# A change to a kernel

A Trainium2 kernel in raw Bass. Each change is traced through the code before it is run; then its result is given, and at the end why.

## The inputs

From the reference program:

~~~python
D_MODEL = 1024
BATCH = 1
SEQ = 1024
DEPTH = 1
ATTN_Q_HEADS = 8
ATTN_KV_HEADS = 2
HEAD_DIM = 64
ATTN_WIDTH = ATTN_Q_HEADS * HEAD_DIM
KV_WIDTH = ATTN_KV_HEADS * HEAD_DIM
WINDOW = 128
ATTN_BLOCK = 128
N_REL_BUCKETS = 32
REL_MAX_DISTANCE = 128
SSM_HEADS = 8
SSM_HEAD_DIM = 64
SSM_WIDTH = SSM_HEADS * SSM_HEAD_DIM
SSM_STATE = 128
SSM_GROUPS = 2
SSM_BC = SSM_GROUPS * SSM_STATE
SSM_CONV = 4
SSM_CHUNK = 256
MIX_WIDTH = ATTN_WIDTH + SSM_WIDTH
IN_SPLITS = (ATTN_WIDTH, KV_WIDTH, KV_WIDTH, SSM_WIDTH, SSM_WIDTH, SSM_BC, SSM_BC, SSM_HEADS)
IN_PROJ_WIDTH = sum(IN_SPLITS)
D_FF = 2816
FFN_CONV = 3
NORM_EPS = 1e-6
N_MOD = 6
kernel_name = "hymba_swa_sink_ssd_convffn_adaln"
_drawn_inputs = setup_inputs
def setup_inputs(seed: int = 0) -> dict:
    key = jax.random.key(seed)
    ks = iter(jax.random.split(key, 32))
    f32 = jnp.float32
    nrm = lambda shape, scale: jax.random.normal(next(ks), shape, f32) * scale
    gain = lambda shape: 1.0 + nrm(shape, 0.05)
    x = nrm((BATCH, SEQ, D_MODEL), 1.0)
    c = nrm((BATCH, D_MODEL), 1.0)
    rel_bias = nrm((N_REL_BUCKETS, ATTN_Q_HEADS), 0.5)
    w_ada = nrm((DEPTH, D_MODEL, N_MOD * D_MODEL), D_MODEL ** -0.5)
    b_ada = nrm((DEPTH, N_MOD * D_MODEL), 0.02)
    pre_mix_w = gain((DEPTH, D_MODEL))
    w_in = nrm((DEPTH, D_MODEL, IN_PROJ_WIDTH), D_MODEL ** -0.5)
    attn_sinks = nrm((DEPTH, ATTN_Q_HEADS), 0.5)
    ssm_conv_w = nrm((DEPTH, SSM_CONV, SSM_WIDTH + 2 * SSM_BC), SSM_CONV ** -0.5)
    ssm_conv_b = nrm((DEPTH, SSM_WIDTH + 2 * SSM_BC), 0.02)
    dt0 = jnp.exp(jax.random.uniform(next(ks), (DEPTH, SSM_HEADS), f32,
                                     math.log(1e-3), math.log(1e-1)))
    ssm_dt_bias = dt0 + jnp.log(-jnp.expm1(-dt0))
    ssm_a_log = jnp.log(jax.random.uniform(next(ks), (DEPTH, SSM_HEADS), f32, 1.0, 16.0))
    ssm_d = gain((DEPTH, SSM_HEADS))
    ssm_norm_w = gain((DEPTH, SSM_WIDTH))
    w_out = nrm((DEPTH, MIX_WIDTH, D_MODEL), MIX_WIDTH ** -0.5)
    post_mix_w = gain((DEPTH, D_MODEL))
    pre_ffn_w = gain((DEPTH, D_MODEL))
    w_up = nrm((DEPTH, D_MODEL, 2 * D_FF), D_MODEL ** -0.5)
    ffn_conv_w = nrm((DEPTH, FFN_CONV, 2 * D_FF), FFN_CONV ** -0.5)
    ffn_conv_b = nrm((DEPTH, 2 * D_FF), 0.02)
    w_down = nrm((DEPTH, D_FF, D_MODEL), D_FF ** -0.5)
    post_ffn_w = gain((DEPTH, D_MODEL))
    return {"x": x, "c": c, "rel_bias": rel_bias, "w_ada": w_ada, "b_ada": b_ada,
            "pre_mix_w": pre_mix_w, "w_in": w_in, "attn_sinks": attn_sinks,
            "ssm_conv_w": ssm_conv_w, "ssm_conv_b": ssm_conv_b, "ssm_dt_bias": ssm_dt_bias,
            "ssm_a_log": ssm_a_log, "ssm_d": ssm_d, "ssm_norm_w": ssm_norm_w,
            "w_out": w_out, "post_mix_w": post_mix_w, "pre_ffn_w": pre_ffn_w,
            "w_up": w_up, "ffn_conv_w": ffn_conv_w, "ffn_conv_b": ffn_conv_b,
            "w_down": w_down, "post_ffn_w": post_ffn_w}
def setup_inputs(seed=0):
    import zlib
    import numpy as np
    out = dict(_drawn_inputs(seed))
    spreads = {}
    factors = {'attn_sinks': 8.0,
     'ssm_conv_b': 6.025,
     'ssm_d': 7.838,
     'ssm_norm_w': 2.685,
     'ffn_conv_b': 5.793}
    for name, (base, spread) in spreads.items():
        noise = np.random.default_rng([zlib.crc32(name.encode()), seed]).standard_normal(out[name].shape)
        drawn = base * np.exp(spread * noise) if base else spread * noise
        out[name] = __import__('jax').numpy.asarray(drawn.astype(out[name].dtype))
    for name, factor in factors.items():
        out[name] = (out[name] * factor).astype(out[name].dtype)
    return out
~~~

## The kernel

This version passes the check below. Parts that the changes do not touch are left out, as marked.

~~~python
import math
from contextlib import ExitStack
import numpy as np
import concourse.bass as bass
from concourse import mybir
D = 1024
T = 1024
P = 128
KT = D // P
NB = T // P
H = 8
HD = 64
NPAIR = H // 2
GROUPS = 2
FF = 2816
FT = FF // P
NBUCKET = 32
# ... lines 18 to 27 stand in the diff
SLOT = [14, 15, 16, 17, 18, 19, 20, 21, 0, 1, 2, 3, 8, 9, None, 4, 5, 6, 7]
CONV = [8, 9, 10, 11, 12, 13, 6, 7]
# ... lines 30 to 40 left out
def shape_constants():
    i = np.arange(P)
    squares = np.concatenate([
# ... lines 44 to 55 left out
def hybrid_layer_kernel(nc, x, c, rel_bias, w_ada, b_ada, pre_mix_w, w_in, attn_sinks, ssm_conv_w,
# ... lines 57 to 64 left out
    x2, out2 = x[0], out[0]
    w_in2, w_out2, w_up2, w_down2, w_ada2 = w_in[0], w_out[0], w_up[0], w_down[0], w_ada[0]
# ... lines 67 to 72 stand in the diff
            return ctx.enter_context(nc.sbuf_tensor(name, shape, dt))
        def sem(name):
            return ctx.enter_context(nc.semaphore(name))
        with nc.sbuf_tensor("big", [P, FT, T], f32) as big:
            pass
        sb("below_tokens", [P, 8, T])
        b21_lo = sb("b21_lo", [P, 2, T], f32r)
# ... lines 80 to 85 stand in the diff
        w_hi = sb("w_hi", [P, 2, T], f32r)
        w_lo = sb("w_lo", [P, 2, T], f32r)
        with nc.sbuf_tensor("scratch", [P, 4 * T], f32) as scratch:
            pass
        s34_w = sb("s34_w", [P, 2, T], f32r)
        sb("above_s34", [P, 2, T])
        gate_rows = sb("gate_rows", [P, 2, D])
# ... lines 93 to 99 left out
        st = sb("st", [P, 128])
# ... lines 101 to 104 left out
        ps = ctx.enter_context(nc.psum_tensor("ps", [P, 8 * 512], f32))
        def bank(b, n=1):
            return ps[:, b * 512:(b + n) * 512]
        def ring(t, u):
            return t[:, u % 2, :]
        def flat(tiles):
            return tiles.rearrange("p a b -> p (a b)")
# ... lines 112 to 115 left out
        def x_in(b):
            return (raw if b % 4 < 2 else gate_rows)[:, b % 2, :]
# ... lines 118 to 148 left out
        ext_sb = scratch[0:H, 2960:2960 + EXT]
        raw_late = flat(big[:, 4:6, :])
        c_gate, c_val, f_new, gate_t = (big[:, n, :] for n in range(4))
        s12_first, s34_first = big[:, 19, :], big[:, 18, :]
# ... lines 153 to 159 stand in the diff
        b21_op = (four_tiles(tok[:, 8:10, :]), four_tiles(b21_lo[:, :, :]))
        t3_op = (four_tiles(tok[:, 0:2, :]), four_tiles(tok[:, 6:8, :]))
        t1_op, t2_op, t4_op, b22_op = (
            (four_tiles(a_hi[:, 2 * n:2 * n + 2, :]), four_tiles(a_lo[:, 2 * n:2 * n + 2, :])) for n in range(4))
# ... lines 164 to 173 left out
        TOKEN_SPLITS = [("b11", 0), ("b11", 1), ("b21", 0), ("b21", 1), ("t1", EARLY), ("t2", EARLY), ("t4", EARLY),
# ... lines 175 to 192 left out
                    "s34": weight_sum(p)[1]}[kind]
# ... lines 194 to 203 stand in the diff
        def dt_slot(v):
            return dtv[:, v, :] if v <= CD else dt_tmp[:, v - T2, :]
        esk = [st[:, 64:72], st[:, 72:80]]
# ... lines 207 to 217 left out
        def x1T_bank(b):
# ... lines 219 to 225 stand in the diff
        s_bd, s_bw = sem("bias_vectors_stored"), sem("bias_windows_loaded")
        s_xr = [sem(f"x_reloaded{i}") for i in range(2)]
        s_x1 = [sem(f"x1_stored{i}") for i in range(2)]
        s_x1l = sem("x1_reloaded")
        s_out = [sem(f"out_stored{i}") for i in range(2)]
# ... lines 231 to 239 left out
        s_whi, s_wlo, s_wu = sem("w_hi_ready"), sem("w_lo_ready"), sem("w_unit_used")
# ... lines 241 to 272 left out
        s_uh, s_ul = sem("up_weights_hi"), sem("up_weights_lo")
# ... lines 274 to 291 stand in the diff
        @block.sync
        def _(sp):
# ... lines 294 to 300 stand in the diff
                for half in range(2):
                    js = slice(half * KT // 2, (half + 1) * KT // 2)
# ... lines 303 to 307 left out
            sp.dma_start(sq[:, :], squares[:, 0:3 * P]).then_inc(s_const, 16)
            sp.dma_start(flip, squares[:, 3 * P:]).then_inc(s_const, 16)
# ... lines 310 to 341 left out
            def load_in(n):
                dst = ring(raw, n).rearrange("p (k n) -> p k n", k=KT)
# ... lines 344 to 366 left out
            def load_xr(b):
                sp.dma_start(xr[:, b % 2, :], x2[b * P:(b + 1) * P, :]).then_inc(s_xr[b % 2], 16)
            def load_out(k, done):
                sp.dma_start(w_out_at(k), w_out2[k * P:(k + 1) * P, :]).then_inc(done, 16)
            for k in range(2):
                sp.wait_ge(s_wlo, U_OUT + k - 1)
# ... lines 373 to 376 left out
            for k in range(6, KT):
                sp.wait_ge(s_wlo, U_OUT + k - 5)
                load_out(k, s_w[(U_OUT + k) % 2])
# ... lines 380 to 389 stand in the diff
                    sp.dma_start(dst, w_up2[:, bass.ds(p * P + half * FF, P)].rearrange("(k p) n -> p k n", p=P))\
                        .then_inc(s_uw[par], 16)
            def store_f(p):
                sp.wait_ge(s_f, p + 1)
                sp.dma_start(f_d[bass.ds(p * P, P), :], f_new).then_inc(s_fst, 16)
            sp.wait_ge(s_wlo, U_OUT + KT)
            load_pair(0, 0)
            for b in range(NB):
                sp.wait_ge(s_mx, b + 1)
                sp.dma_start(x1_d[b * P:(b + 1) * P, :], xr[:, b % 2, :]).then_inc(s_x1[b % 2], 16)
# ... lines 400 to 402 left out
                    load_xr(b + 2)
# ... lines 404 to 415 stand in the diff
            pair_traffic(0, 1)
# ... lines 417 to 455 stand in the diff
        def _(pool):
# ... lines 457 to 460 left out
            def link(ins):
                chain[0] += 1
                ins.then_inc(s_pc, 1)
                pool.wait_ge(s_pc, chain[0])
            def rstd(dst, src, width, done):
                link(pool.tensor_scalar(src, src, 1.0 / width, EPS, ALU.mult, ALU.add))
                power = minus_half if src.shape[1] == 1 else minus_half.to_broadcast(list(src.shape))
                pool.tensor_tensor(dst, src, power, ALU.pow).then_inc(done, 1)
# ... lines 469 to 479 left out
            for e in range(2):
                src = bass.AP(bias_d.tensor, 4 * e * EXT, [[1, P], [EXT, NPAIR], [1, 2 * P]])
# ... lines 482 to 514 left out
            for i in range(NB + 2):
# ... lines 516 to 526 left out
                if i == 3:
                    weight_sums(0, 0, first=True)
            weight_sums(1, 1)
            with pool.Fori(1, FT // 2) as i:
# ... lines 531 to 537 stand in the diff
        def _(act):
# ... lines 539 to 541 left out
            def link(ins):
                chain[0] += 1
# ... lines 544 to 550 stand in the diff
            def x_evacuate(b):
                act.wait_ge(s_xT, b + 1)
                act.activation(xnT[:, :, b * P:(b + 1) * P],
                               bank(2 * (b % 3), 2).rearrange("p (k t) -> p k t", k=KT), ACT.Copy).then_inc(s_xe, 1)
# ... lines 555 to 563 stand in the diff
                x_squares(b)
# ... lines 565 to 573 left out
            def h_hi(k):
                act.wait_ge(s_hA if k % 2 else s_h, k // 2 + 1)
                act.activation(a_hi[:, k, :], xnT[:, k, :], ACT.Copy).then_inc(s_hhi, 1)
# ... lines 577 to 585 left out
            def evacuate(n):
                act.wait_ge(s_wu, n + 1)
                src = bank(2 * (n % 2), 2)
# ... lines 589 to 785 left out
            def copy_product(p, par, n, first=False):
                bk = 4 * par + (3, 1, 3, 3)[n]
                act.wait_ge(s_up, p * PRODUCTS + (1, 3, 4, 7)[n])
                if not first:
                    act.wait_ge(s_ad, (p - 1) * 4 + (1, 4, 2, 3)[n])
                act.activation(snap[:, n, :], bank(bk), ACT.Copy).then_inc(s_cp, 1)
# ... lines 792 to 822 left out
            act.wait_ge(s_bl, TOKEN_SPLITS.index(("t1", LATE)) + 1)
# ... lines 824 to 826 left out
            token_hi(14)
# ... lines 828 to 836 stand in the diff
            def up_pair(p, par, second=False, before=None):
                copy_product(p - 1, 1 - par, 3, first=second)
                weight_hi(p, par, "s34")
                gelu(p - 1)
                copy_product(p, par, 0)
                val_first_tap(p - 1, first=second)
                copy_product(p, par, 1)
                if before is None:
                    weight_hi(p + 1, 1 - par, "a1")
                else:
                    before(0)
                copy_product(p, par, 2)
                if before is None:
                    weight_hi(p + 1, 1 - par, "s12")
                    weight_hi(p + 1, 1 - par, "a22")
# ... lines 852 to 876 stand in the diff
                    up_pair(i * 2 + par, par)
# ... lines 878 to 925 stand in the diff
            def link(ins):
                chain[0] += 1
                ins.then_inc(s_dv, 1)
                dve.wait_ge(s_dv, chain[0])
            def normalise(b):
                dve.wait_ge(s_rs, b + 1)
                dve.tensor_scalar(x_in(b), x_in(b), st[:, 8 + b:9 + b], None, ALU.mult).then_inc(s_xn, 1)
            def sum_chunk(n):
# ... lines 934 to 936 left out
                part = acc[:, n * 512:(n + 1) * 512]
                link(dve.tensor_scalar(part, chunk[n % 2][:, 0, :], ca[:, 1, 0:1], None, ALU.mult))
                for j in range(1, KT):
                    if j == KT // 2:
                        dve.wait_ge(s_ada[n % 2][1], 16 * (n // 2 + 1))
                    ins = dve.scalar_tensor_tensor(out=part, in0=chunk[n % 2][:, j, :], scalar=ca[:, 1, j:j + 1],
# ... lines 943 to 975 left out
            def split_lo(u, du=0):
                dve.wait_ge(s_whi, du + (u + 1))
                dve.tensor_tensor(ring(w_lo, u), ring(raw, u), ring(w_hi, u).bitcast(f32), ALU.subtract)\
                    .then_inc(s_wlo, 1)
# ... lines 980 to 1295 left out
            def assemble(p, par, n):
                bk, dst, last = ((0, c_gate[:, 0:512], 2), (1, c_gate[:, 512:1024], 6), (2, c_val[:, 0:512], 7),
# ... lines 1298 to 1302 left out
            def up_taps(p, val):
                dst, src = (f_new, c_val) if val else (gate_t, c_gate)
                dve.wait_ge(s_u0, p * 2 + (1 + val))
                dve.scalar_tensor_tensor(out=dst[:, 1:], in0=src[:, 0:T - 1], scalar=column(C_FFN + 44 + FT * val, p),
                                         in1=dst[:, 1:], op0=ALU.mult, op1=ALU.add).then_inc(s_uc, 1)
                dve.wait_ge(s_uc, p * 2 + (1 + val))
                dve.scalar_tensor_tensor(out=dst[:, 2:], in0=src[:, 0:T - 2], scalar=column(C_FFN + FT * val, p),
                                         in1=dst[:, 2:], op0=ALU.mult, op1=ALU.add).then_inc(s_u1, 1)
            def up_gate(p):
                dve.wait_ge(s_ge, p + 1)
                dve.wait_ge(s_u1, p * 2 + 2)
                dve.tensor_tensor(f_new, f_new, gate_t, ALU.mult).then_inc(s_f, 1)
            def finish_pair(p, par, between=None):
                up_taps(p, 0)
                assemble(p, par, 2)
                assemble(p, par, 3)
                if between is not None:
                    between()
                up_taps(p, 1)
                up_gate(p)
# ... lines 1323 to 1395 stand in the diff
            def x_transpose(b):
# ... lines 1397 to 1412 left out
            def sum_columns(n, col):
                pe.wait_ge(s_acc, n + 1)
                for f in range(4):
                    src = n * 512 + f * P
# ... lines 1417 to 1434 left out
            def split_products(outs, lhs_of, rhs_of, first, last):
                for p, (a, b) in enumerate(((0, 0), (0, 1), (1, 0))):
                    for j, out in enumerate(outs):
                        mm = pe.matmul(out, lhs_of[a], rhs_of(b, j), start=first and p == 0, stop=last and p == 2)
                return mm
# ... lines 1440 to 1720 left out
            def first_products(p, par):
                y, x_bank = 4 * par, 4 * par + 3
                first = isinstance(p, int) and p == 0
# ... lines 1724 to 1734 left out
            def other_products(p, par):
# ... lines 1736 to 1743 left out
                pe.wait_ge(s_ul, p * 4 + 3)
                product(v, a22_op, t4_op, True)
                tokens_ready(p, "b22")
                pe.wait_ge(s_ul, p * 4 + 4)
# ... lines 1748 to 1757 left out
            with pe.Fori(1, FT // 2) as i:
# ... lines 1759 to 1815 stand in the diff
def kernel(**inputs):
# ... lines 1817 to 1829 left out
~~~

## The check

Each version is built for the chip and then run in the instruction-level simulator with its race detector on. The run must end, and the outputs must be finite and agree with the reference within bounds. A version can fail by a data race, a semaphore race, a deadlock, NaN or inf, wrong values, a read of memory that it has not written, or a refusal by the build. The simulator fills memory that was never written with NaN and refuses most reads of bytes that still belong to an earlier tile.

## Change 1, to the kernel above

~~~diff
--- before.py
+++ after.py
@@ -18,10 +18,12 @@
 EXT = 3 * P
 EPS = 1e-6
 NEG = -1e30
-U_IN, U_DT, U_OUT, U_DOWN = 0, 14, 19, 27
-U_END = 49
+U_IN, U_DT, U_OUT = 0, 14, 19
 PRODUCTS = 7
-DOWN_UNITS = FT // 2
+KH = FT // 2
+DOWN_STEPS = PRODUCTS * KH
+DOWN_RING = 4
+F_SEMS = 6
 SSM_W = H * HD
 Q, K, V, CC, XS, BB, Z = 0, 4, 5, 6, 8, 12, 15
 COLUMN = [0, 1, 2, 3, 4, 5, 16, 17, 6, 7, 8, 9, 14, 15, 18, 10, 11, 12, 13]
@@ -67,6 +69,7 @@
     bias_d = nc.dram_tensor("bias_by_distance", (H, EXT), f32).ap()
     x1_d = nc.dram_tensor("residual_after_mixer", (T, D), f32).ap()
     f_d = nc.dram_tensor("ffn_hidden", (FF, T), f32).ap()
+    t_d = nc.dram_tensor("down_weight_sums", (FF, D), f32).ap()
     ctx = ExitStack()
     with ctx:
         def sb(name, shape, dt=f32):
@@ -80,6 +83,8 @@
         a22_w = sb("a22_w", [P, 2, 512], f32r)
         sb("between_tokens", [P, T])
         tok = sb("tok", [P, 10, T], f32r)
+        with nc.sbuf_tensor("spare", [P, 2 * KT, T], f32) as spare:
+            pass
         a_hi = sb("a_hi", [P, KT, T], f32r)
         a_lo = sb("a_lo", [P, KT, T], f32r)
         raw = sb("raw", [P, 2, T])
@@ -153,7 +158,9 @@
         s12, s34 = gate_rows[:, 0, :], big[:, 11, :]
         t1_sum = scratch[:, 2048:4096].rearrange("p (k t) -> p k t", k=4)
         snap = scratch[:, 2048:4096].rearrange("p (s t) -> p s t", s=4)
-        f_ring = big[:, 14:18, :]
+        down_low, down_high = big[:, 6, :], big[:, 7, :]
+        F_PLACE = (14, 15, 16, 17, 6, 7, 20, 21, 8, 9, 11, 4, 5, 10, 12, 13, 18, 19, 0, 1, 3, 2)
+        J1, J2, J5, J6, J3, J7, J4 = range(PRODUCTS)
         def four_tiles(tiles):
             return flat(tiles).rearrange("p (k t) -> p k t", k=4)
         b11_op = (four_tiles(tok[:, 2:4, :]), four_tiles(tok[:, 4:6, :]))
@@ -194,10 +201,29 @@
         def weight_dst(kind):
             return {"a1": (w_hi[:, 1, :], w_lo[:, 1, :]), "s12": (w_hi[:, 0, :], w_lo[:, 0, :]),
                     "a22": a22_op, "s34": (s34_w[:, 0, :], s34_w[:, 1, :])}[kind]
-        half0 = scratch[:, 0:4096].rearrange("p (b n) -> p b n", b=NB)
         junk_d = normw[:, :]
         def x1_again(b):
-            return (a_hi if b < 4 else a_lo)[:, 4 + b % 4, :].bitcast(f32)
+            if b < 4:
+                return spare[:, (6, 7, 14, 15)[b], :]
+            return scratch[:, (b - 4) * T:(b - 3) * T]
+        def f_tile(k):
+            return big[:, F_PLACE[k], :]
+        def down_lhs(s):
+            j, k = divmod(s, KH)
+            return {J1: f_tile(k)[:, 0:512], J2: f_tile(KH + k)[:, 0:512], J5: f_tile(k)[:, 512:1024],
+                    J6: f_tile(k)[:, 512:1024], J3: f_tile(KH + k)[:, 0:512], J7: f_tile(k)[:, 512:1024],
+                    J4: f_tile(KH + k)[:, 512:1024]}[j]
+        def half_of(t, n):
+            return t[:, n // 2, (n % 2) * 512:(n % 2 + 1) * 512]
+        def down_rhs(s):
+            return half_of(raw, s % DOWN_RING)
+        def lhs_op(s):
+            return half_of(a_hi, s % DOWN_RING), half_of(a_lo, s % DOWN_RING)
+        def rhs_op(s):
+            n = (s + 2) % DOWN_RING
+            return half_of(w_hi, n), half_of(w_lo, n)
+        c11, c12, c22, c21 = (flat(spare[:, n:n + 2, :]).rearrange("p (t n) -> p t n", t=4) for n in (2, 4, 10, 12))
+        gated21 = flat(big[:, 14:16, :]).rearrange("p (t n) -> p t n", t=4)
         SINK, DTB, EA, DD, NM, DEN, DEN_ODD, REC = range(8)
         DT, ADT, FS, TE, CD, T2, T3, T4 = range(8)
         minus_half = st[:, 62:63]
@@ -219,7 +245,7 @@
             return 2 if b < NB - 2 else b - 2
         s_const = sem("c_and_constants_loaded")
         s_small, s_late = sem("early_vectors_loaded"), sem("late_vectors_loaded")
-        s_x = [sem(f"x_block_loaded{i}") for i in range(NB)]
+        s_x = [sem(f"x_block_loaded{i}") for i in range(4)]
         s_ada = [[sem(f"ada_chunk_loaded{i}_half{j}") for j in range(2)] for i in range(2)]
         s_w = [sem(f"w_unit_loaded{i}") for i in range(2)]
         s_wm = [sem(f"middle_w_out_loaded{i}") for i in range(2)]
@@ -274,18 +300,17 @@
         s_up, s_cp, s_ad = sem("up_product_done"), sem("up_product_copied"), sem("up_block_assembled")
         s_u0, s_uc, s_u1 = sem("up_first_tap"), sem("up_second_tap"), sem("up_taps_done")
         s_ge, s_f, s_fst = sem("gelu_done"), sem("f_ready"), sem("f_stored")
-        s_fr = [sem(f"f_reloaded{i}") for i in range(4)]
-        s_fh, s_fl, s_fu = sem("f_hi_ready"), sem("f_lo_ready"), sem("f_first_tile_used")
-        s_dn, s_d0 = sem("down_bank_done"), sem("down_half0_evacuated")
-        s_hq, s_hg = sem("down_half0_squares"), sem("down_half0_gated")
+        s_tw, s_ts, s_tst = sem("down_rows_loaded"), sem("down_weight_sums_made"), sem("down_weight_sums_stored")
+        s_fr = [sem(f"f_reloaded{i}") for i in range(F_SEMS)]
+        s_dw = [sem(f"down_rhs_loaded{i}") for i in range(DOWN_RING)]
+        s_rh, s_rl = sem("down_rhs_hi"), sem("down_rhs_lo")
+        s_lh, s_ll, s_ls = sem("down_lhs_hi"), sem("down_lhs_lo"), sem("down_lhs_summed")
+        s_dp, s_dt = sem("down_step_done"), sem("down_tile_done")
+        s_dc, s_da = sem("down_product_copied"), sem("down_block_assembled")
         s_dq, s_dr, s_do = sem("down_squares"), sem("down_rstd"), sem("out_rows_ready")
+        s_dg = sem("down_rows_gated")
         s_dv, s_ac = sem("dve_chain"), sem("act_chain")
         block = ctx.enter_context(nc.Block())
-        def bank_done(eng, s, half, b, u):
-            if b < NB - 1:
-                eng.wait_ge(s, (NB - 1) * half + b + 1)
-            else:
-                eng.wait_ge(s_wu, u + 1)
         def loaded(u):
             return 16 * (u // 2 + 1 + min(2, u // 2 + 1) - (u > U_DT and u % 2 == U_DT % 2)
                          - 2 * (u >= U_OUT + 6))
@@ -294,7 +319,7 @@
             def load_x(b):
                 if b >= 4:
                     sp.wait_ge(s_xT, b - 3)
-                sp.dma_start(x_in(b), x2[b * P:(b + 1) * P, :]).then_inc(s_x[b], 16)
+                sp.dma_start(x_in(b), x2[b * P:(b + 1) * P, :]).then_inc(s_x[b % 4], 16)
             def load_chunk(n):
                 if n >= 2:
                     sp.wait_ge(s_acc, n - 1)
@@ -380,10 +405,6 @@
             sp.wait_ge(s_wlo, U_OUT + 4)
             load_xr(0)
             load_xr(1)
-            def load_rows(u, w, half, k0):
-                sp.dma_start(ring(raw, u).rearrange("p (k n) -> p k n", k=2),
-                             w[bass.ds(k0 * P, 2 * P), half * 512:(half + 1) * 512]
-                             .rearrange("(k p) n -> p k n", p=P)).then_inc(s_w[u % 2], 16)
             def load_pair(p, par):
                 for half in range(2):
                     dst = raw_pair(par)[:, half * T:(half + 1) * T].rearrange("p (k n) -> p k n", k=KT)
@@ -404,12 +425,25 @@
             sp.wait_ge(s_t3, 2)
             sp.wait_ge(s_bl, TOKEN_SPLITS.index(("t3", EARLY)))
             load_pair(1, 1)
+            def load_sums(k):
+                if not isinstance(k, int) or k > 0:
+                    sp.wait_ge(s_tst, k * 32)
+                sp.dma_start(down_low, w_down2[bass.ds(k * P, P), :]).then_inc(s_tw, 16)
+                sp.dma_start(down_high, w_down2[bass.ds(k * P + KH * P, P), :]).then_inc(s_tw, 16)
+            def store_sums(k):
+                sp.wait_ge(s_ts, k * 4 + 4)
+                sp.dma_start(t_d[bass.ds(k * P, P), :], down_low).then_inc(s_tst, 16)
+                sp.dma_start(t_d[bass.ds(k * P + KH * P, P), :], down_high).then_inc(s_tst, 16)
             def pair_traffic(i, par, first=False, last=False):
                 p = i * 2 + par
                 if not last:
                     sp.wait_ge(s_ul, p * 4 + 3)
                     sp.wait_ge(s_us, p * 2 + 2)
                     load_pair(p + 2, par)
+                if par == 0 and not first:
+                    store_sums(i - 1)
+                if par == 1 and not last:
+                    load_sums(i)
                 if not first:
                     store_f(p - 1)
             pair_traffic(0, 0, first=True)
@@ -417,39 +451,63 @@
             with sp.Fori(1, FT // 2 - 1) as i:
                 for par in range(2):
                     pair_traffic(i, par)
-            def load_f(q):
-                k = q % FT
-                if q >= 4:
-                    sp.wait_ge(s_fl, q - 3)
-                elif q == 0:
-                    sp.wait_ge(s_up, PRODUCTS * (FT - 1) + 1)
-                if q < FT:
-                    sp.wait_ge(s_fst, 16 * (k + 1))
-                sp.dma_start(f_ring[:, q % 4, :], f_d[k * P:(k + 1) * P, :]).then_inc(s_fr[q % 4], 16)
+            def load_rhs(s):
+                j, k = divmod(s, KH)
+                table, high, half = {J1: (w_down2, 0, 0), J2: (w_down2, 1, 0), J5: (t_d, 0, 0), J6: (t_d, 1, 1),
+                                     J3: (w_down2, 1, 1), J7: (t_d, 0, 1), J4: (t_d, 1, 0)}[j]
+                row = (high * KH + k) * P
+                if s >= DOWN_RING:
+                    sp.wait_ge(s_rl, s - DOWN_RING + 1)
+                sp.dma_start(down_rhs(s), table[row:row + P, half * 512:(half + 1) * 512])\
+                    .then_inc(s_dw[s % DOWN_RING], 16)
+            def load_f(k):
+                if k >= F_SEMS:
+                    sp.wait_ge(s_fr[k % F_SEMS], 16 * (k // F_SEMS))
+                sp.dma_start(f_tile(k), f_d[k * P:(k + 1) * P, :]).then_inc(s_fr[k % F_SEMS], 16)
+            p = FT - 1
             pair_traffic(FT // 2 - 1, 0, last=True)
+            load_sums(KH - 1)
             sp.wait_ge(s_ul, 4 * (FT - 2) + 4)
-            load_rows(U_DOWN, w_down2, 0, 0)
-            for q in range(2):
-                load_f(q)
-            pair_traffic(FT // 2 - 1, 1, last=True)
-            for u in range(U_DOWN, U_END):
-                m = u - U_DOWN
-                if m >= 1:
-                    if m >= 2:
-                        sp.wait_ge(s_wlo, u - 1)
-                    load_rows(u, w_down2, m // DOWN_UNITS, 2 * (m % DOWN_UNITS))
-                if m == 1:
-                    store_f(FT - 1)
-                for q in (2 * m + 2, 2 * m + 3):
-                    if q < 2 * FT:
-                        load_f(q)
+            for s in range(DOWN_RING):
+                load_rhs(s)
+            sp.wait_ge(s_up, PRODUCTS * p + 1)
+            for k in range(4):
+                sp.wait_ge(s_fst, 16 * (k + 1))
+                load_f(k)
+            store_sums(KH - 1)
+            store_f(p - 1)
+            sp.wait_ge(s_tst, 32 * KH)
+            for k in range(4, 6):
+                load_f(k)
+            sp.wait_ge(s_up, PRODUCTS * p + 2)
+            for k in range(6, 10):
+                load_f(k)
+            sp.wait_ge(s_ul, 4 * p + 4)
+            for k in range(10, 13):
+                load_f(k)
+            sp.wait_ge(s_up, PRODUCTS * p + 5)
+            load_f(13)
+            sp.wait_ge(s_up, PRODUCTS * p + 7)
+            for k in range(14, 18):
+                load_rhs(k - 10)
+                load_f(k)
+            sp.wait_ge(s_u1, 2 * FT)
+            for k in range(18, 20):
+                load_rhs(k - 10)
+                load_f(k)
+            sp.wait_ge(s_f, FT)
+            sp.wait_ge(s_fst, 16 * (FT - 1))
+            load_f(20)
             for n in range(2):
                 sp.wait_ge(s_x1[n], 16 * NB // 2)
-            for b in range(NB):
-                sp.dma_start(x1_again(b), x1_d[b * P:(b + 1) * P, :]).then_inc(s_x1l, 16)
+            for s in range(10, DOWN_STEPS):
+                load_rhs(s)
+                if 2 * KH <= s < 2 * KH + NB:
+                    b = s - 2 * KH
+                    sp.dma_start(x1_again(b), x1_d[b * P:(b + 1) * P, :]).then_inc(s_x1l, 16)
             for b in range(NB):
                 sp.wait_ge(s_do, b + 1)
-                sp.dma_start(out2[b * P:(b + 1) * P, :], ring(raw, b)).then_inc(s_out[b % 2], 16)
+                sp.dma_start(out2[b * P:(b + 1) * P, :], x1_again(b)).then_inc(s_out[b % 2], 16)
             for n in range(2):
                 sp.wait_ge(s_out[n], 16 * NB // 2)
         @block.gpsimd
@@ -531,7 +589,7 @@
                 for par in range(2):
                     weight_sums(i * 2 + par, par)
             for b in range(NB):
-                pool.wait_ge(s_dq, b + 1)
+                pool.wait_ge(s_dq, b + 1 + (4 if b < 4 else 8))
                 link(pool.tensor_tensor(st[:, 88 + b:89 + b], st[:, 88 + b:89 + b], st[:, 96 + b:97 + b], ALU.add))
                 rstd(st[:, 104 + b:105 + b], st[:, 88 + b:89 + b], D, s_dr)
         @block.scalar
@@ -544,7 +602,7 @@
                 ins.then_inc(s_ac, 1)
                 act.wait_ge(s_ac, chain[0])
             def x_squares(b):
-                act.wait_ge(s_x[b], 16)
+                act.wait_ge(s_x[b % 4], 16 * (b // 4 + 1))
                 if b >= 1:
                     act.wait_ge(s_sq, b)
                 act.activation(x_sq, x_in(b), ACT.Square, accum_out=st[:, b:b + 1]).then_inc(s_sq, 1)
@@ -555,9 +613,7 @@
             def split_hi(u, du=0):
                 slot = u % 2
                 act.wait_ge(s_w[slot], du * 8 + loaded(u))
-                if u in (U_DOWN, U_DOWN + 1):
-                    act.wait_ge(s_up, PRODUCTS * (FT - 1) + (2 if u == U_DOWN else 4))
-                elif u >= 2:
+                if u >= 2:
                     act.wait_ge(s_wu, du + (u - 1))
                 act.activation(ring(w_hi, u), ring(raw, u), ACT.Copy).then_inc(s_whi, 1)
             for b in range(NB):
@@ -828,9 +884,9 @@
             weight_hi(0, 0, "s34")
             copy_product(0, 0, 1, first=True)
             token_hi(15)
+            copy_product(0, 0, 2, first=True)
             token_hi(16)
             weight_hi(1, 1, "a1")
-            copy_product(0, 0, 2, first=True)
             weight_hi(1, 1, "s12")
             weight_hi(1, 1, "a22")
             gate_first_tap(0, first=True)
@@ -852,25 +908,38 @@
                 else:
                     before(1)
                 gate_first_tap(p)
-            def f_loaded(half, kk, kk0, e):
-                q = FT * half + 2 * kk0 + e
-                act.wait_ge(s_fr[q % 4], (kk - kk0) * 8 + 16 * (q // 4 + 1))
-                return f_ring[:, q % 4, :]
-            def f_split_hi(half, kk, e, skip=0, kk0=None):
-                kk0 = kk if kk0 is None else kk0
-                if isinstance(kk, int) and half == 0 and kk == 0:
-                    act.wait_ge(s_up, PRODUCTS * (FT - 1) + 3)
-                elif e == 0:
-                    act.wait_ge(s_fu, kk + (DOWN_UNITS * half - skip))
-                else:
-                    act.wait_ge(s_wu, kk + (U_DOWN + DOWN_UNITS * half - skip))
-                act.activation(a_hi[:, e, :], f_loaded(half, kk, kk0, e), ACT.Copy).then_inc(s_fh, 1)
+            def down_hi(s):
+                j, k = divmod(s, KH)
+                act.wait_ge(s_dw[s % DOWN_RING], 16 * (s // DOWN_RING + 1))
+                if s >= DOWN_RING:
+                    act.wait_ge(s_dp, s - DOWN_RING + 1)
+                else:
+                    act.wait_ge(s_up, PRODUCTS * (FT - 1) + (4 if s >= 2 else 3))
+                act.activation(rhs_op(s)[0], down_rhs(s), ACT.Copy).then_inc(s_rh, 1)
+                if j in (J1, J2):
+                    f_no = k + KH * (j == J2)
+                    if f_no < FT - 1:
+                        act.wait_ge(s_fr[f_no % F_SEMS], 16 * (f_no // F_SEMS + 1))
+                    else:
+                        act.wait_ge(s_f, FT)
+                elif j != J4:
+                    act.wait_ge(s_ls, KH * (J5, J6, J3, J7).index(j) + k + 1)
+                act.activation(lhs_op(s)[0], down_lhs(s), ACT.Copy).then_inc(s_lh, 1)
             def down_start(step):
-                if step == 0:
-                    split_hi(U_DOWN)
-                else:
-                    for e in range(2):
-                        f_split_hi(0, 0, e)
+                for s in (2 * step, 2 * step + 1):
+                    down_hi(s)
+            def down_copy(dst, j, b0):
+                act.wait_ge(s_dp, KH * (j + 1))
+                for b in range(4):
+                    act.activation(dst[:, b, :], bank(b0 + b), ACT.Copy).then_inc(s_dc, 1)
+            squares = [0]
+            def down_squares(src, b, col, made):
+                act.wait_ge(s_da, made)
+                if squares[0] > 0:
+                    act.wait_ge(s_dq, squares[0])
+                squares[0] += 1
+                act.activation(junk_d, src[:, b % 4, :], ACT.Square, accum_out=st[:, col + b:col + b + 1])\
+                    .then_inc(s_dq, 1)
             up_pair(1, 1, second=True)
             with act.Fori(1, FT // 2 - 1) as i:
                 for par in range(2):
@@ -878,48 +947,30 @@
             up_pair(FT - 2, 0)
             up_pair(FT - 1, 1, before=down_start)
             copy_product(FT - 1, 1, 3)
+            down_hi(4)
             gelu(FT - 1)
+            down_hi(5)
             val_first_tap(FT - 1)
-            def down_unit(half, kk0, dk, split_next=True):
-                for e in range(2):
-                    f_split_hi(half, dk + kk0, e, kk0=kk0)
-                if split_next:
-                    split_hi(U_DOWN + DOWN_UNITS * half + kk0 + 1, dk)
-            for half in range(2):
-                split_hi(U_DOWN + DOWN_UNITS * half + 1)
-                with act.Fori(0, 4) as i:
-                    down_unit(half, 1, i * 2)
-                    down_unit(half, 2, i * 2)
-                if half == 1:
-                    for e in range(2):
-                        act.activation(a_hi[:, 2 + e, :], f_loaded(1, FT // 2 - 2, FT // 2 - 2, e), ACT.Copy)\
-                            .then_inc(s_fh, 1)
-                    for b in range(NB):
-                        act.wait_ge(s_d0, b + 1)
-                        if b >= 1:
-                            act.wait_ge(s_hq, b)
-                        act.activation(junk_d, half0[:, b, :], ACT.Square, accum_out=st[:, 88 + b:89 + b])\
-                            .then_inc(s_hq, 1)
-                if half == 0:
-                    down_unit(half, 9, 0)
-                    down_unit(half, 10, 0)
-                else:
-                    f_split_hi(1, DOWN_UNITS - 1, 0, skip=1)
-                    split_hi(U_END - 1)
-                    f_split_hi(1, DOWN_UNITS - 1, 1, skip=1)
-                if half == 0:
-                    f_split_hi(1, 0, 0)
-                    for b in range(NB):
-                        bank_done(act, s_dn, 0, b, U_DOWN + DOWN_UNITS - 1)
-                        act.activation(half0[:, b, :], bank(b), ACT.Copy).then_inc(s_d0, 1)
-                    f_split_hi(1, 0, 1)
-            for b in range(NB):
-                bank_done(act, s_dn, 1, b, U_END - 1)
-                if b >= 1:
-                    act.wait_ge(s_dq, b)
-                else:
-                    act.wait_ge(s_hq, NB)
-                act.activation(junk_d, bank(b), ACT.Square, accum_out=st[:, 96 + b:97 + b]).then_inc(s_dq, 1)
+            for s in range(6, DOWN_STEPS):
+                j, k = divmod(s, KH)
+                down_hi(s)
+                if k == DOWN_RING - 1:
+                    if j == J2:
+                        down_copy(c11, J1, 0)
+                    elif j == J6:
+                        down_copy(c22, J5, 4)
+                    elif j == J3:
+                        down_copy(c12, J6, 0)
+                    elif j == J4:
+                        down_copy(c21, J7, 0)
+                if j == J5 and 5 <= k < 9:
+                    down_squares(c11, k - 5, 88, k - 4)
+                if j == J7 and 5 <= k < 9:
+                    down_squares(c12, k - 5, 96, k)
+                if j == J4 and 6 <= k < 10:
+                    down_squares(c22, k - 2, 96, k + 3)
+            for b in range(4, NB):
+                down_squares(c21, b, 88, b + 9)
         @block.vector
         def _(dve):
             chain = [0]
@@ -1323,73 +1374,119 @@
             def next_weights(p, par):
                 for kind in ("a1", "s12", "a22"):
                     weight_lo(p, par, kind)
-            def up_pair(p, par, last=False):
+            def up_pair(p, par, last=False, sums=None):
                 finish_pair(p - 1, 1 - par, lambda: weight_lo(p, par, "s34"))
                 assemble(p, par, 0)
                 if last:
-                    split_lo(U_DOWN)
-                    for e in range(2):
-                        f_split_lo(0, 0, e)
+                    for s in range(2):
+                        down_lo(s)
                 else:
                     next_weights(p + 1, 1 - par)
                 assemble(p, par, 1)
+                if sums is not None:
+                    down_sums(sums)
+                if last:
+                    for s in range(2, 4):
+                        down_lo(s)
+            def down_lo(s):
+                dve.wait_ge(s_rh, s + 1)
+                dve.tensor_tensor(rhs_op(s)[1], down_rhs(s), rhs_op(s)[0].bitcast(f32), ALU.subtract).then_inc(s_rl, 1)
+                dve.wait_ge(s_lh, s + 1)
+                dve.tensor_tensor(lhs_op(s)[1], down_lhs(s), lhs_op(s)[0].bitcast(f32), ALU.subtract).then_inc(s_ll, 1)
+            def down_sums(k):
+                w11, w12, w21, w22 = (w[:, n:n + 512] for w in (down_low, down_high) for n in (0, 512))
+                dve.wait_ge(s_tw, k * 32 + 32)
+                dve.tensor_tensor(w11, w12, w11, ALU.subtract).then_inc(s_ts, 1)
+                dve.wait_ge(s_ts, k * 4 + 1)
+                dve.tensor_tensor(w12, w22, w12, ALU.subtract).then_inc(s_ts, 1)
+                dve.wait_ge(s_ts, k * 4 + 2)
+                dve.tensor_tensor(w22, w22, w11, ALU.subtract).then_inc(s_ts, 1)
+                dve.wait_ge(s_ts, k * 4 + 3)
+                dve.tensor_tensor(w21, w21, w22, ALU.subtract).then_inc(s_ts, 1)
             dve.wait_ge(s_bl, N_SPLITS)
             assemble(0, 0, 0)
             next_weights(1, 1)
             assemble(0, 0, 1)
-            def f_split_lo(half, kk, e, kk0=None):
-                q = FT * half + 2 * (kk if kk0 is None else kk0) + e
-                dve.wait_ge(s_fh, kk * 2 + (FT * half + e + 1))
-                dve.tensor_tensor(a_lo[:, e, :], f_ring[:, q % 4, :], a_hi[:, e, :].bitcast(f32),
-                                  ALU.subtract).then_inc(s_fl, 1)
-            up_pair(1, 1)
+            up_pair(1, 1, sums=0)
             with dve.Fori(1, FT // 2 - 1) as i:
                 for par in range(2):
-                    up_pair(i * 2 + par, par)
-            up_pair(FT - 2, 0)
+                    up_pair(i * 2 + par, par, sums=i if par else None)
+            up_pair(FT - 2, 0, sums=KH - 1)
             up_pair(FT - 1, 1, last=True)
-            finish_pair(FT - 1, 1)
-            def down_unit(half, kk0, dk, split_next=True):
-                for e in range(2):
-                    f_split_lo(half, dk + kk0, e, kk0)
-                if split_next:
-                    split_lo(U_DOWN + DOWN_UNITS * half + kk0 + 1, dk)
-            for half in range(2):
-                split_lo(U_DOWN + DOWN_UNITS * half + 1)
-                with dve.Fori(0, 4) as i:
-                    down_unit(half, 1, i * 2)
-                    down_unit(half, 2, i * 2)
-                if half == 0:
-                    down_unit(half, 9, 0)
-                    down_unit(half, 10, 0)
-                    for e in range(2):
-                        f_split_lo(1, 0, e)
-                else:
-                    for e in range(2):
-                        dve.wait_ge(s_fh, 2 * FT - 3 + e)
-                        dve.tensor_tensor(a_lo[:, 2 + e, :], f_ring[:, (2 * FT - 4 + e) % 4, :], a_hi[:, 2 + e, :].bitcast(f32),
-                                          ALU.subtract).then_inc(s_fl, 1)
-                    for b in range(NB):
-                        dve.wait_ge(s_hq, b + 1)
-                        dve.tensor_tensor(half0[:, b, :], half0[:, b, :], gate_rows[:, 1, 0:512],
-                                          ALU.mult).then_inc(s_hg, 1)
-                    f_split_lo(1, DOWN_UNITS - 1, 0)
-                    split_lo(U_END - 1)
-                    f_split_lo(1, DOWN_UNITS - 1, 1)
-            dve.wait_ge(s_x1l, 16 * NB)
-            dve.wait_ge(s_hg, NB)
-            for b in range(NB):
-                left, right = ring(raw, b)[:, 0:512], ring(raw, b)[:, 512:1024]
-                dve.wait_ge(s_dq, b + 1)
-                if b >= 2:
-                    dve.wait_ge(s_out[b % 2], 16 * (b // 2))
-                link(dve.tensor_tensor(right, bank(b), gate_rows[:, 1, 512:1024], ALU.mult))
+            finish_pair(FT - 1, 1, lambda: down_lo(4))
+            def lhs_sum(q):
+                j, k = divmod(q, KH)
+                low, high = f_tile(k), f_tile(KH + k)
+                left, right = slice(0, 512), slice(512, 1024)
+                dst, a, b, op = ((low[:, right], low[:, right], high[:, right], ALU.add),
+                                 (low[:, right], low[:, right], low[:, left], ALU.subtract),
+                                 (high[:, left], high[:, left], low[:, right], ALU.subtract),
+                                 (low[:, right], high[:, right], low[:, right], ALU.subtract))[j]
+                if j == 1:
+                    dve.wait_ge(s_ll, J5 * KH + k + 1)
+                dve.tensor_tensor(dst, a, b, op).then_inc(s_ls, 1)
+            def down_add(dst, copies, b0, n, tail=None):
+                for b in range(4):
+                    dve.wait_ge(s_dc, copies + b + 1)
+                    if tail is not None and b < 3:
+                        dve.wait_ge(s_dt, tail + b + 1)
+                    else:
+                        dve.wait_ge(s_dp, n)
+                    dve.tensor_tensor(dst[:, b, :], dst[:, b, :], bank(b0 + b), ALU.add).then_inc(s_da, 1)
+            gate_half = gate_rows[:, 1, 0:512], gate_rows[:, 1, 512:1024]
+            def out_rows(b, left, right):
                 dve.wait_ge(s_dr, b + 1)
-                for part, src, x1 in ((left, half0[:, b, :], x1_again(b)[:, 0:512]),
-                                      (right, right, x1_again(b)[:, 512:1024])):
-                    ins = dve.scalar_tensor_tensor(out=part, in0=src, scalar=st[:, 104 + b:105 + b], in1=x1,
+                x1 = x1_again(b)
+                for part, src in ((x1[:, 0:512], left), (x1[:, 512:1024], right)):
+                    ins = dve.scalar_tensor_tensor(out=part, in0=src, scalar=st[:, 104 + b:105 + b], in1=part,
                                                    op0=ALU.mult, op1=ALU.add)
                 ins.then_inc(s_do, 1)
+            def gate_low(b):
+                dve.wait_ge(s_dq, 4 + b + 1)
+                for n, c in enumerate((c11, c12)):
+                    dve.tensor_tensor(c[:, b, :], c[:, b, :], gate_half[n], ALU.mult).then_inc(s_dg, 1)
+            for s in range(5, DOWN_STEPS):
+                j, k = divmod(s, KH)
+                if k == 2 and j == J5:
+                    down_add(c11, 0, 4, 2 * KH, tail=0)
+                elif k == 3 and j == J7:
+                    down_add(c12, 8, 4, (J3 + 1) * KH)
+                elif k == 3 and j == J4:
+                    down_add(c22, 4, 0, (J7 + 1) * KH)
+                down_lo(s)
+                if J2 <= j <= J3:
+                    if j == J5:
+                        if k >= 1:
+                            lhs_sum(KH * (j - J2) + k - 1)
+                        if k == KH - 1:
+                            lhs_sum(KH * (j - J2) + k)
+                    else:
+                        lhs_sum(KH * (j - J2) + k)
+                if j == J7 and k >= 7:
+                    gate_low(k - 7)
+                if j == J4 and 1 <= k < 5:
+                    if k == 1:
+                        dve.wait_ge(s_x1l, 16 * NB)
+                    dve.wait_ge(s_dg, 2 * k)
+                    out_rows(k - 1, c11[:, k - 1, :], c12[:, k - 1, :])
+                if j == J4 and 7 <= k < KH:
+                    b = k - 7
+                    dve.wait_ge(s_dq, 8 + b + 1)
+                    dve.tensor_tensor(c22[:, b, :], c22[:, b, :], gate_half[1], ALU.mult).then_inc(s_dg, 1)
+            dve.wait_ge(s_dg, 12)
+            for b in range(5):
+                if b < 4:
+                    dve.wait_ge(s_dc, 12 + b + 1)
+                    if b < 3:
+                        dve.wait_ge(s_dt, 3 + b + 1)
+                    else:
+                        dve.wait_ge(s_dp, DOWN_STEPS)
+                    dve.tensor_tensor(c21[:, b, :], c21[:, b, :], bank(4 + b), ALU.add).then_inc(s_da, 1)
+                    dve.wait_ge(s_da, 13 + b)
+                    dve.tensor_tensor(gated21[:, b, :], c21[:, b, :], gate_half[0], ALU.mult).then_inc(s_dg, 1)
+                if b >= 1:
+                    dve.wait_ge(s_dg, 12 + b)
+                    out_rows(b + 3, gated21[:, b - 1, :], c22[:, b - 1, :])
         @block.tensor
         def _(pe):
             pe.wait_ge(s_const, 48)
@@ -1759,57 +1856,54 @@
                 for par in range(2):
                     first_products(i * 2 + par, par)
                     other_products(i * 2 + par, par)
-            def row_products(u, e, first, last, per_bank=None, done=None):
-                ws = slice(e * 512, (e + 1) * 512)
-                for b in range(NB):
-                    if per_bank:
-                        per_bank(b)
-                    ts = slice(b * P, (b + 1) * P)
-                    mm = split_products([bank(b)], (a_hi[:, e, ts], a_lo[:, e, ts]),
-                                        lambda s, j: ring((w_hi, w_lo)[s], u)[:, ws], first, last)
-                    if done is not None and b < NB - 1:
-                        mm.then_inc(done, 1)
+            def down_step(s, b, fresh, last):
+                ts = slice(b * P, (b + 1) * P)
+                hi, lo = lhs_op(s)
+                bk = bank((4 if s // KH in (J2, J5, J3, J4) else 0) + b)
+                for m, (a, w) in enumerate(((hi, 0), (hi, 1), (lo, 0))):
+                    mm = pe.matmul(bk, a[:, ts], rhs_op(s)[w], start=fresh and m == 0, stop=last and m == 2,
+                                   skip_group_check=s // KH in (J6, J3, J7))
                 return mm
-            def down_unit(half, kk0, dk):
-                u = U_DOWN + DOWN_UNITS * half + kk0
-                pe.wait_ge(s_wlo, dk + (u + 1))
-                for e in range(2):
-                    q = FT * half + 2 * kk0 + e
-                    pe.wait_ge(s_fl, dk * 2 + (q + 1))
-                    first, last = kk0 == 0 and e == 0, kk0 == DOWN_UNITS - 1 and e == 1
-                    bank_ready = None
-                    if first and half == 0:
-                        def bank_ready(b):
-                            pe.wait_ge(s_ad, 4 * FT - 4 + max(0, b - 3))
-                    if first and half == 1:
-                        def bank_ready(b):
-                            pe.wait_ge(s_d0, b + 1)
-                    mm = row_products(u, e, first, last, bank_ready, s_dn if last else None)
-                    if e == 0:
-                        mm.then_inc(s_fu, 1)
-                mm.then_inc(s_wu, 1)
-            for half in range(2):
-                down_unit(half, 0, 0)
-                with pe.Fori(0, 4) as i:
-                    down_unit(half, 1, i * 2)
-                    down_unit(half, 2, i * 2)
-                if half == 0:
-                    down_unit(half, 9, 0)
-                    down_unit(half, 10, 0)
-            for b in range(NB):
-                ts = slice(b * P, (b + 1) * P)
-                for n in range(4):
-                    u, ws = U_END - 2 + n // 2, slice((n % 2) * 512, (n % 2 + 1) * 512)
-                    if b == 0:
-                        pe.wait_ge(s_wlo, u + 1)
-                        pe.wait_ge(s_fl, 2 * FT - 3 + n)
-                    at = (n + 2) % 4
-                    mm = split_products([bank(b)], (a_hi[:, at, ts], a_lo[:, at, ts]),
-                                        lambda s, j: ring((w_hi, w_lo)[s], u)[:, ws], False, n == 3)
-                    if b == NB - 1 and n % 2:
-                        mm.then_inc(s_wu, 1)
-                if b < NB - 1:
-                    mm.then_inc(s_dn, 1)
+            def operands(s):
+                pe.wait_ge(s_rl, s + 1)
+                pe.wait_ge(s_ll, s + 1)
+            def bank_ready(j, b):
+                if j == J1:
+                    pe.wait_ge(s_ad, 4 * FT - 4)
+                elif j == J2:
+                    pe.wait_ge(s_ad, 4 * FT)
+                elif j == J5:
+                    pe.wait_ge(s_da, b + 1)
+                elif j == J6:
+                    pe.wait_ge(s_dc, b + 1)
+                elif j == J3:
+                    pe.wait_ge(s_dc, 4 + b + 1)
+                elif j == J7:
+                    pe.wait_ge(s_dc, 8 + b + 1)
+                else:
+                    pe.wait_ge(s_da, 4 + b + 1)
+            TAIL = {J2: 2, J4: DOWN_RING}
+            for j in range(PRODUCTS):
+                tail = TAIL.get(j, 0)
+                adds_on = j in (J6, J3, J7)
+                for k in range(KH - tail):
+                    s = j * KH + k
+                    operands(s)
+                    for b in range(4):
+                        if k == 0:
+                            bank_ready(j, b)
+                        mm = down_step(s, b, k == 0 and not adds_on, k == KH - 1)
+                    mm.then_inc(s_dp, 1)
+                for b in range(4 if tail else 0):
+                    for k in range(KH - tail, KH):
+                        s = j * KH + k
+                        if b == 0:
+                            operands(s)
+                        mm = down_step(s, b, False, k == KH - 1)
+                        if b == 3:
+                            mm.then_inc(s_dp, 1)
+                    if b < 3:
+                        mm.then_inc(s_dt, 1)
 _INS = ["x", "c", "rel_bias", "w_ada", "b_ada", "pre_mix_w", "w_in", "attn_sinks", "ssm_conv_w", "ssm_conv_b",
         "ssm_dt_bias", "ssm_a_log", "ssm_d", "ssm_norm_w", "w_out", "post_mix_w", "pre_ffn_w", "w_up",
         "ffn_conv_w", "ffn_conv_b", "w_down", "post_ffn_w"]
~~~

### Trace

1. Hunks in order.
 - Constants: U_DOWN goes; KH=11, DOWN_STEPS=77, DOWN_RING=4, F_SEMS=6.
 - DRAM `t_d`. `spare` overlays `a_hi`/`a_lo` (16 tiles).
 - `down_low/high` = big 6,7; `F_PLACE`; the operand, c-block and `gated21` views; `x1_again`.
 - `s_x` 8→4; new down semaphores.
 - sync: sums traffic, `load_rhs`, `load_f`, x1 reload, output from `x1_again`.
 - gpsimd: new `s_dq` threshold.
 - scalar: `copy_product(0,0,2)` moved earlier, `down_hi`, copies, squares.
 - vector: `down_lo`, `down_sums`, `lhs_sum`, adds, gating, rows.
 - tensor: seven products, banks 0-3 and 4-7.

2. Algebra. `down_sums` gives T1=B12-B11, T3=B22-B12, T2=B22-T1 and B21-T2=-T4. `load_rhs` takes T1, T2, B22, T3, -T4 for J5, J6, J3, J7, J4. `lhs_sum` makes S1=A21+A22, S2=S1-A11, S4=A12-S2, and A22-S2=A11-A21=S3. Banks 0-3 collect M1, +M6, +M7; banks 4-7 hold M2, then M5+M3, then -M4. c11=M1+M2, c12=(M1+M6)+(M5+M3), c22=M5+U3, c21=U3-M4. These are the right Winograd sums.

3. Accumulation. `start=fresh and m == 0`, with `fresh` false for J6, J3, J7. The PSUM page of the Trainium skill says a matmul without first_mm adds where the bit is set. The earlier full-bank writes set it and the copies leave it alone, so the additions land.

4. `s_x`. Load 4 waits `s_xT` 1, after block 0 was squared, so semaphore 0 goes 16 then 32 in order; ACT waits `16 * (b // 4 + 1)`. Closed.

5. Layout. big is 22 tiles: 0-7 below, `b21_lo` 8-9, `a22_w` 10, between 11, `tok` 12-21.
 - f0-3 → 14-17 (b11), after product 1.
 - f4,5 → 6,7, after `s_tst` 352, when all sums are stored.
 - f6-9 → 20,21,8,9 (b21), after product 2.
 - f10-12 → 11,4,5 (s34, raw_late), after `s_ul` 4p+4.
 - f13 → 10 (a22), after product 5.
 - f14-17 → 12,13,18,19 (t3), after product 7.
 - f18,19 → 0,1, after `s_u1` 44; f20 → 3, after `s_f` 22; f21 stays in `f_new`, tile 2.
 
 `F_PLACE` uses every tile once. a22 as fifth product fits `other_products`, which waits for b22 and s34 only after it.

6. Are the f rows stored before reload? Loads 0-3 wait `s_fst`; later ones follow `store_f(p - 1)`, whose `s_f` 21 rests on `f_new` being refilled after store 19. That refill wait is in left-out lines. f20 waits `s_fst` 336.

7. Sums ring. Loads use tiles 6,7 in odd pairs, stores in the next even pair; load k waits `s_tst` 32k, the vector engine waits `s_tw` 32k+32 and the store waits `s_ts` 4k+4. k=0: 32, 4. k=5: load after 160, data at 192, sums at 24. k=10: load waits 320, the sums run in `up_pair(FT - 2)`, final 352. Each in-place subtraction waits on the preceding one.

8. Operand rings. `rhs_op(0)` is w_hi[1] first half (a1, free after product 2), `rhs_op(2)` w_hi[0] (s12, free after 4); `lhs_op` 0-3 cover a_hi[0:2] (t1). The waits are product 3 for s<2 and 4 for s=2,3. For s=4, `s_dp` 1; s=40 waits 37; s=76 waits 73. The low parts wait `s_rh`/`s_lh` and so inherit this. Raw slot: `load_rhs(s)` waits `s_rl` s-3, and initially `s_ul` 4(FT-2)+4.

9. In-place left operands. S1 at J2 k writes a half J1 never read. S2 for k-1 comes after J5's low part k-1, with its own `s_ll` wait. S4 at J6 k overwrites A12, read during J2. S3 at J3 k overwrites S2 after J6 split it, and the `s_ls` wait inside `down_hi` orders S4's read of S2 before it. J4 uses A22, never overwritten. Could a count be off? J6 k=0 waits `s_ls` 12, the first S2, made at vector step 23; J7 k=10 waits 44, the last sum. They agree.

10. Deadlock at the join. `load_rhs(4)` needs `s_rl` 1, which needs f0, loaded after product 1 of pair 21: no cycle. ACT `down_hi(4)` needs `load_rhs(4)`, behind product 7 and `s_ul` 88, both reached before. Vector `down_lo(4)` stands after assemble 3, and ACT issues `down_hi(4)` before `gelu`. `down_hi(5)` needs `s_dp` 2 and the second rhs load, both available; then `val_first_tap` frees `s_u1` 44. `load_rhs(9)` needs `s_rl` 6, the vector engine's first loop trip. It advances.

11. Bank handoffs. J1: `s_ad` 84 frees banks 0-3; J2: 88 frees 4-7. J5 waits `s_da` 1-4; J6 `s_dc` 1-4; J3 `s_dc` 5-8; J7 `s_dc` 9-12; J4 `s_da` 5-8. Copies occur at ACT steps 14, 36, 47, 69, waiting `s_dp` 11, 33, 44, 66; adds at vector steps 24, 58, 69. Each awaited step already has its operands, so no cycle. Tails: J2's final two steps and J4's final four run bank by bank; ring 4 holds steps 73-76 once `s_dp` is 73. `s_dt` totals 6, matching `tail + b + 1` and `3 + b + 1`.

12. One overlap remains: at step 69 ACT copies banks 0-3 into c21 while the vector engine adds the same banks into c22, both released by `s_dp` 66. Do those reads conflict? The PSUM page of the Trainium skill says two engines' reads on one bank and quadrant collide on the chip. No data dependency is broken: both only read, and tensor has moved to 4-7. Whether the race detector counts read against read is not shown. This is a risk on the page, not a proven failure in this check.

13. Result buffers. c11, c12 lie in a_hi 2-5, c22, c21 in a_lo 2-5, outside ring tiles 0,1; first written after `s_dp` 11, past every up product. `x1_again` uses a_hi/a_lo 6,7 (b22) and scratch; reloads come after `s_rl` 19 and product 7, so the `snap` reads in assembly are done. `gated21` is f tiles 0,1, last read in J7.

14. Statistics. `s_dq`: c11 1-4, c12 5-8, c22 9-12, c21 13-16. gpsimd waits 5-8 then 13-16, both column sums ready. `gate_low` waits `4 + b + 1`; c22's gate waits 9-12; `s_dg` reaches 8, 12, then 16. The last loop covers rows 4-7. `out_rows` writes x1 in place after `s_x1l` 128; stores wait `s_do`.

15. The moved `copy_product(0, 0, 2)` waits for product 4, the second s12 product with t2. Does it need `token_hi(16)`? The split list is partly left out, but consumption goes t1, t2, t4, b22, t3, so a final split would belong to a later product. snap overlaps `t1_sum`; the t1 LATE wait on `s_bl` precedes it.

16. Semaphores: 11 names go, 19 come, net +8; the total cannot be formed. Whether a new name such as `s_dt` shadows an earlier one is in left-out lines.

17. Weighing: algebra, counts, placements and handoffs agree. The riskiest new access is the paired read of banks 0-3 in step 12; writers are held off since J4 uses banks 4-7, but the two readers stay unordered. A conflict report is the leading alternative; a pass is the likelier forecast.

Verdict before the run: it passes the check (chance of passing: 73 in 100).

### Result

The version failed with a data race.

~~~text
PsumBankConflict: PSUM bank conflict (core 0): Activation READ(ps) and the earlier DVE READ(ps) both use PSUM bank 0, partitions 0-31, and nothing orders them: the earlier instruction is DVE instruction #1045 and engine Activation is only synchronized with DVE instructions through #1032.
Prior Instruction I-4174 : DVE TensorTensor wait:S[down_step_done]>=66 out=[dt.float32@spare_set+10240:[[16384, 128], [1, 512]]] in=[dt.float32@spare_set+10240:[[16384, 128], [1, 512]], dt.float32@ps_set:[[4096, 128], [1, 512]]] op=AluOpType.add  update:S[down_block_assembled]++1
Current Instruction I-2287 : ACT Activation wait:S[down_step_done]>=66 out=[dt.float32@spare_set+12288:[[16384, 128], [1, 512]]] in=[dt.float32@ps_set:[[4096, 128], [1, 512]], 0, 1, 0] func=ActivationFunctionType.Copy  update:S[down_product_copied]++1
~~~

## Trying a fix

Step 12 found it: DVE #1045 (I-4174) is the `c22` add and ACT I-2287 the `c21` copy of bank 0, both released by `s_dp` 66. The add must wait per bank for copies 13-16, so its base becomes 12, which still covers copies 5-8.

~~~diff
--- before.py
+++ after.py
@@ -1453,5 +1453,5 @@
                     down_add(c12, 8, 4, (J3 + 1) * KH)
                 elif k == 3 and j == J4:
-                    down_add(c22, 4, 0, (J7 + 1) * KH)
+                    down_add(c22, 12, 0, (J7 + 1) * KH)
                 down_lo(s)
                 if J2 <= j <= J3:
~~~

Each add into `c22` now follows the ACT copy of its bank, through `s_dc` 13 to 16. No cycle arises: ACT reaches the copies after `down_hi(69)`, which needs only `s_dp` 66 and a load released by `s_rl` 66, both earlier than vector step 69. The other copy and add pairs use different banks or wait on each other's counts, directly or through the tensor engine. The remaining risk is a later fault in the gating or output rows, where the recounted numbers agree. Chance of passing: 88 in 100.

The patched version passed the check.

The run confirms that ordering the `c22` adds behind the `c21` copies clears the report and that no deadlock or second fault shows behind it; the patched version was not run on a chip. The patch cures the fault. It gives up only the freedom of each add to precede the copy of its own bank; copies and adds on different banks may still overlap, and the seven products stay. No other printed place needs mending.

## Why change 1 failed

The deciding rule is on the PSUM page of the Trainium skill and agrees with the message: two engines on one bank and quadrant collide, a scalar read with a vector read included. There it raised the error and mostly returned wrong data, so a chip would likely be harmed where the two overlap (not run). Before the change, the scalar squares and the vector gating both read `bank(b)` too, but the vector engine waited `s_dq` b + 1, which those squares raise.

The trace in hindsight. Step 12 found the exact pair and the rule, then set the finding aside because "whether the race detector counts read against read is not shown". The check's description lists "a data race" and does not mention bank conflicts, and the result shows that this bank conflict counts as one; the skill page step 12 cites names read against read.

Step 11 listed the step-69 copy and add side by side and checked only for cycles; it asked about writers, not about the second reader. Step 17 then ranked a stated, unordered collision below a pass. One detail of step 10 is wrong: `s_rl` 1 does not need f0, since `down_lo(0)` raises it after waiting only `s_rh` 1, which `down_hi(0)` raises before it waits for f0. Its finding of no cycle stands.

To carry over. When a change lets the scalar and vector engines each read the same bank and quadrant of PSUM, check that a wait orders the two reads, directly or through another engine. A shared wait on the same earlier tensor work does not order them against each other, and two unordered reads of one bank and quadrant already conflict.
